# A change to a kernel

A Trainium2 kernel in raw Bass. Each change is traced through the code before it is run; then its result is given, and at the end why.

## The inputs

From the reference program:

~~~python
D_MODEL = 2048
BATCH = 1
SEQ = 256
DEPTH = 1
HEAD_DIM = 128
N_HEADS_SB = (D_MODEL // HEAD_DIM) // 2
N_HEADS_DSA = (D_MODEL // HEAD_DIM) - N_HEADS_SB
SB_WIDTH = N_HEADS_SB * HEAD_DIM
DSA_WIDTH = N_HEADS_DSA * HEAD_DIM
IDX_HEADS = 16
IDX_DIM = 64
TOPK_MAX = 256
ROPE_THETA = 500000.0
ROPE_FRACTION = 4
D_FF = 5504
CONV_WIDTH = 3
Q_BLOCK = 128
EPS = 1e-6
NEG_BIG = -1e30
COL_SIZES = (
    SB_WIDTH, SB_WIDTH, SB_WIDTH,
    DSA_WIDTH, HEAD_DIM, HEAD_DIM,
    IDX_HEADS * IDX_DIM, IDX_DIM,
    IDX_HEADS,
)
IN_COLS = sum(COL_SIZES)
SPLIT_POINTS = tuple(int(v) for v in np.cumsum(COL_SIZES)[:-1])
_first_inputs = first_inputs
_narrow_inputs = first_inputs
DEPTH_2 = 2
CHUNK = 64
A_HEADS = 6
A_DIM = A_HEADS * HEAD_DIM
B_HEADS = 6
B_Q_LORA = 512
B_KV_LORA = 256
B_NOPE = 128
B_ROPE = 64
B_V = 128
B_DIM = B_HEADS * B_V
ROPE_THETA_2 = 10000.0
C_HEADS = 4
C_QK = 64
C_V = 2 * C_QK
C_DIM = C_HEADS * C_V
REL_BUCKETS = 32
REL_MAX_DIST = 128
def setup_inputs(seed=0):
    out = dict(first_inputs(seed))
    for name, value in second_inputs(seed + 1).items():
        if name != "x":
            out[name + "_2"] = value
    return out
def setup_inputs(seed=0):
    import zlib
    import numpy as np
    out = dict(_drawn_inputs(seed))
    spreads = {}
    factors = {'norm_g_2': 8.0,
     'b_forget_2': 4.833,
     'mla_q_norm_g_2': 8.0,
     'w_uq_2': 4.701,
     'mla_kv_norm_g_2': 8.0,
     'w_ukv_2': 3.452,
     'lambda_q1_2': 8.0,
     'lambda_k1_2': 8.0,
     'lambda_q2_2': 64.0,
     'lambda_k2_2': 64.0,
     'diff_subln_g_2': 8.0,
     'rel_bias_2': 2.907,
     'final_norm_g_2': 8.795}
    for name, (base, spread) in spreads.items():
        noise = np.random.default_rng([zlib.crc32(name.encode()), seed]).standard_normal(out[name].shape)
        drawn = base * np.exp(spread * noise) if base else spread * noise
        out[name] = __import__('jax').numpy.asarray(drawn.astype(out[name].dtype))
    for name, factor in factors.items():
        out[name] = (out[name] * factor).astype(out[name].dtype)
    return out
~~~

## The kernel

This version passes the check below. Parts that the changes do not touch are left out, as marked.

~~~python
from contextlib import ExitStack
import numpy as np
import concourse.bass as bass
from concourse import mybir
F32 = mybir.dt.float32
F32R = mybir.dt.float32r
I32 = mybir.dt.int32
ALU = mybir.AluOpType
ACT = mybir.ActivationFunctionType
AX = mybir.AxisListType
P = 128
T = 256
# ... lines 13 to 22 left out
DFF = 5504
FT = DFF // P
# ... lines 25 to 37 left out
V_W = V_CB + 4 * 2 * FT
# ... lines 39 to 68 left out
def build_program(nc, x, c, positions, w_ada, b_ada, norm1_g, w_in, sb_norm_g, dsa_norm_g, w_out, norm2_g,
                  w_up, conv_w, conv_b, w_down, final_norm_g, norm_g_2, w_in_2, b_forget_2, mla_q_norm_g_2,
# ... lines 71 to 76 left out
    with ctx:
# ... lines 78 to 94 left out
        PV = sb("PV", V_W)
        MODC = sb("MODC", 96)
        BADA = sb("BADA", 96)
        SM = sb("SM", 388)
        PS = ctx.enter_context(nc.psum_tensor("PS", [P, 8, 512], F32))
        sems = {}
        def S(name):
            if name not in sems:
                sems[name] = ctx.enter_context(nc.semaphore(name))
            return sems[name]
# ... lines 105 to 116 left out
        ACTF = BIG[:, 0:FT * T].rearrange("p (k t) -> p k t", t=T)
        TAIL = BIG[:, FT * T:2 * W2]
# ... lines 119 to 122 left out
        SCOL = SM[:, 112:128]
# ... lines 124 to 140 left out
        def ge(eng, sem, v):
            if isinstance(v, int) and v <= 0:
                return
            eng.wait_ge(sem, v)
# ... lines 145 to 154 left out
            def add(self, name, k=1):
                self.n[name] = self.n.get(name, 0) + k
                return self.n[name]
# ... lines 158 to 191 left out
        first_pieces = [Piece(0, k, w_in[0], cols, 16, None, "first", 4 if 5 <= k <= 8 else 0)
# ... lines 193 to 199 left out
        for name, slots, chunks in (("w_in", 44, 11), ("w_out", 16, 0), ("w_up", 88, 0), ("w_down", FT, 0)):
# ... lines 201 to 230 left out
        def hi(act, gs, reg, per_slot, j, size):
# ... lines 232 to 234 left out
            ge(act, S("mm_done"), reg * 2 + (q - 3))
# ... lines 236 to 244 left out
        def three_terms(pe, parts, hi_at, lo_at, first, last):
# ... lines 246 to 252 left out
            for part in parts:
                term(part, 0, start=first and part[0] not in seen)
                seen.add(part[0])
                term(part, 1)
            pe.wait_ge(S("lo_done"), lo_at)
            left = [part[0] for part in parts]
            for part in parts:
                left.remove(part[0])
                mm = term(part, 2, stop=last and part[0] not in left)
            mm.then_inc(S("mm_done"), 1)
        wada_v = w_ada[0].rearrange("(p k) n -> p k n", k=KT)
        def ada_head(u):
            return isinstance(u, int) and u < 4
        def ada_done(u, kt):
            return u * 16 + (kt - 64)
        def ada_slot(u, kt):
            i = (u * KT + kt) % 12 if ada_head(u) else kt % 4
            return AD[:, i * 1024:(i + 1) * 1024] if i < 4 else BIG[:, 1024 * (i + 1):1024 * (i + 2)]
        def ada_load(sp, u, kt):
            t = u * KT + kt
            if ada_head(u) or isinstance(u, int) and u == 4 and kt < 4:
                ge(sp, S("ada_pe"), t - (11 if ada_head(u) else 3))
            else:
                ge(sp, S("ada_mac"), ada_done(u, kt) - 3)
            if ada_head(u):
                src = wada_v[:, kt, 0:4096].rearrange("p (v n) -> p v n", v=2)[:, :, 512 * u:512 * u + 512]
                dst = ada_slot(u, kt).rearrange("p (v n) -> p v n", v=2)
            else:
                dst = ada_slot(u, kt)
                src = wada_v[:, kt, u * 1024:u * 1024 + 1024] if isinstance(u, int) else \
                    wada_v[:, kt, bass.ds(u * 1024, 1024)]
            sp.dma_start(dst, src).then_inc(head_in[t % 12] if ada_head(u) else ada_in[kt % 4], 16)
        def ada_landed(eng, u, kt):
            if ada_head(u):
                t = u * KT + kt
                eng.wait_ge(head_in[t % 12], 16 * (t // 12 + 1))
            else:
                eng.wait_ge(ada_in[kt % 4], (u - 4) * 64 + 16 * (kt // 4 + 1))
        def ada_acc(u):
            if isinstance(u, int) and u == 8:
                return TAIL1[:, 1024:2048]
            if isinstance(u, int) and u in (5, 7):
                return B1[:, 0, VSB:VSB + 1024] if u == 5 else TAIL1[:, 0:1024]
            return WK[:, 2048:3072] if isinstance(u, int) and u in (1, 3) else ACC
        def ada_mac(dve, u, kt):
            w = ada_slot(u, kt)
            acc = ada_acc(u)
            ada_landed(dve, u, kt)
            if kt == 0:
# ... lines 302 to 308 stand in the diff
                dve.scalar_tensor_tensor(acc, w, CS[:, kt:kt + 1], acc, ALU.mult, ALU.add)\
                   .then_inc(S("ada_mac"), 1)
        def ada_reduce(pe, u, bank=7):
            pe.wait_ge(S("ada_mac"), ada_done(u, KT))
            if bank == 7:
                ge(pe, S("ada_out"), u * 1)
            for j in range(8):
                mm = pe.matmul(PS[:, bank, j:j + 1], ada_acc(u)[:, j * P:(j + 1) * P], ones[:, 0:1], start=True, stop=True)
            mm.then_inc(S("ada_red"), 1)
        def ada_matvec(pe, u, kt):
            ada_landed(pe, u, kt)
            if kt == 0:
                if u == 0:
                    pe.wait_ge(S("c_silu"), 1)
                    pe.wait_ge(S("kx_zero"), 1)
                ge(pe, S("ada_out"), u)
                pe.matmul(PS[:, 7, 0:T], KX[:, 0:P], KX[:, 0:T], start=True, stop=False)
            w = ada_slot(u, kt)
            col = CS[:, kt:kt + 1].broadcast_to((P, 32))
            for j in range(4):
                mm = pe.matmul(PS[32 * j:32 * j + 32, 7, 0:T], col, w[:, j * T:(j + 1) * T], start=False,
                               stop=kt == KT - 1)
            mm.then_inc(S("ada_pe"), 1)
        MODR = WK[:, 2048:2304]
        def ada_rows(dve, u):
            dve.wait_ge(S("ada_pe"), KT * (u + 1))
            dve.tensor_copy(MODR, PS[:, 7, 0:T]).then_inc(S("ada_rows"), 1)
        def ada_columns(pe, u):
            pe.wait_ge(S("ada_rows"), u + 1)
            for i in range(2):
                mm = pe.transpose(PS[:, 7, T + i * P:T + (i + 1) * P], MODR[:, i * P:(i + 1) * P], ident)
            mm.then_inc(S("ada_red"), 1)
        def ada_out(dve, u, bank=7):
            dve.wait_ge(S("ada_red"), u + 1)
            if ada_head(u):
                src = PS[:, 7, T:2 * T].rearrange("p (i v j z) -> p v j i z", i=2, v=2, j=2)
                for v in range(2):
                    mod, b = (t[:, 16 * v + 4 * u:16 * v + 4 * u + 4].rearrange("p (j i) -> p j i", i=2) for t in (MODC, BADA))
                    op = dve.tensor_tensor(mod, src[:, v, :, :, 0], b, ALU.add)
            else:
                sl = slice(u * 8, u * 8 + 8) if isinstance(u, int) else bass.ds(u * 8, 8)
                op = dve.tensor_tensor(MODC[:, sl], PS[:, bank, 0:8], BADA[:, sl], ALU.add)
            op.then_inc(S("ada_out"), 1)
        def ada_kts(part, s8):
            if part == 3:
                return range(12 + s8, 13 + s8) if s8 < 4 else range(0)
            return range(4 * part + s8 // 2, 4 * part + s8 // 2 + s8 % 2)
        def slot_of(ph, it, par, s):
            gs, reg = ph.g0 + ph.spc * par + s, it * (2 * ph.spc)
            return (gs + reg, 0) if isinstance(it, int) else (gs, reg)
        def chunk_sp(sp, ph, it, par, n=None, ada=None):
            n = n or ph.n
            for s in range(ph.spc):
                gs, reg = slot_of(ph, it, par, s)
                ge(sp, S("lo_done"), reg * 2 + 2 * (gs - 3))
# ... lines 364 to 401 left out
        def first_hooks(who, prep, lead=3):
            if who == "pe":
                return {gi: (lambda e, kp=gi + lead: prep(e, kp)) for gi in range(8 - lead)}
            return {gi: (lambda e, kp=gi: prep(e, kp)) for gi in range(8)}
        def slot_sp(sp, pc, gs, s):
            ge(sp, S("lo_done"), 2 * (gs - 3))
# ... lines 408 to 497 left out
        def piece_pe(pe, pc, after, stat=None):
# ... lines 499 to 571 left out
        def block2_input(eng, who, l, first=None, second=None, beside=None, stat=None, lat_stat=None):
            for i, pc in enumerate(pieces[l]):
# ... lines 574 to 579 left out
                if pc.k is not None:
# ... lines 581 to 585 left out
                    for gi, fn in ((first if pc.k == 0 else second if pc.k == 1 else None) or {}).items():
# ... lines 587 to 604 left out
        def kout(eng, who, name, w, kts, src, tally, macs=None, ring=8, wait=None, beside=None, second=None,
# ... lines 606 to 613 left out
            for i in range(2 * kts):
# ... lines 615 to 620 left out
                if who == "sp":
                    if j == 0:
                        ge(eng, S("lo_done"), 2 * (gs - 3))
                    eng.dma_start(raw_slot(gs)[:, j * GR:(j + 1) * GR],
                                  w[kt * P:(kt + 1) * P, c * GR:(c + 1) * GR]).then_inc(raw_in[gs % RAW], 16)
                elif who == "act":
                    if split:
                        if wait:
                            wait(eng, kt)
                        ge(eng, S("mm_done"), max(q - 3, 2 * g0 - 2))
# ... lines 631 to 664 left out
                                ada_mac(eng, *mac_of(IN_MACS + k))
                if beside and c == 1:
                    beside(eng, kt)
                if early and c == 0:
                    if ahead and n == 7:
                        early(eng, n, {"act": weight_hi, "dve": weight_lo}.get(who))
                    else:
                        early(eng, n)
        def last_two(pe, q, parts):
            def terms(k, t, last):
                bank, o, lh, ll, wh, wl = parts[k][t]
                pe.matmul(o, lh, wh, start=False, stop=False)
                pe.matmul(o, ll, wh, start=False, stop=False)
                return pe.matmul(o, lh, wl, start=False, stop=last)
            for pair in range(2):
                for k in range(2):
                    if pair == 0:
                        pe.wait_ge(S("hi_done"), q + k + 1)
                        pe.wait_ge(S("lo_done"), q + k + 1)
                    for t in (2 * pair, 2 * pair + 1):
                        mm = terms(k, t, k == 1)
                        if k == 1 and t < 3:
                            mm.then_inc(S("tile_done"), 1)
                    if pair == 1:
                        mm.then_inc(S("mm_done"), 1)
        def kout_add(eng, who, name, kts, c, tally, gated, gate_row=None, rows=64):
            q_end = 2 * place[name][0] + (c + 1) * kts
            def product_done(t):
                if c == 1 and t < 3:
                    eng.wait_ge(S("tile_done"), tally.add("td"))
                else:
                    eng.wait_ge(S("mm_done"), q_end)
            for t in range(4):
                i, n2, h = 4 * c + t, t // 2, t % 2
                col = c * 1024 + n2 * 512
                xs = Xv[:, h, col:col + 512]
                ps = PS[:, 4 * c + t, :]
                k = tally.add("add")
                if not gated:
                    if who == "dve":
                        product_done(t)
                        eng.tensor_tensor(xs, ps, xs, ALU.add).then_inc(S("x_add"), 1)
                    continue
                tmp = WK[:, (i % 4) * 512:(i % 4 + 1) * 512]
                if who == "dve":
                    product_done(t)
                    if i >= 4:
                        eng.wait_ge(S("x_add"), k - 4)
# ... lines 713 to 719 stand in the diff
        def rsqrt(dve, r, y, t, ms, chain):
            chain(dve.tensor_scalar(y.bitcast(I32), ms.bitcast(I32), -0.5, RSQRT_SEED, ALU.mult, ALU.add))
            for step in range(3):
                chain(dve.tensor_tensor(t, y, y, ALU.mult))
                chain(dve.scalar_tensor_tensor(t, t, -0.5, ms, ALU.mult, ALU.mult))
                if step < 2:
                    chain(dve.scalar_tensor_tensor(y, t, 1.5, y, ALU.add, ALU.mult))
            dve.scalar_tensor_tensor(r, t, 1.5, y, ALU.add, ALU.mult).then_inc(S("rm_r"), 1)
        def rms(eng, who, parts, widths, tally, chain=None):
            n = len(parts)
            sq = tally.add("rm_sq", n)
            k = tally.add("rm")
            s, ms, y, r, t = ST[:, 0:n], ST[:, 8:8 + n], ST[:, 16:16 + n], ST[:, 24:24 + n], STT_[:, 0:n]
            if who == "act":
                for i, (src, junk) in enumerate(parts):
                    eng.activation(junk, src, ACT.Square, accum_out=ST[:, i:i + 1]).then_inc(S("rm_sq"), 1)
            elif who == "dve":
                eng.wait_ge(S("rm_sq"), sq)
                i = 0
                while i < n:
                    j = i
                    while j < n and widths[j] == widths[i]:
                        j += 1
                    op = eng.tensor_scalar(ms[:, i:j], s[:, i:j], 1.0 / widths[i], EPS, ALU.mult, ALU.add)
                    i = j
                chain(op)
                rsqrt(eng, r, y, t, ms, chain)
                eng.wait_ge(S("rm_r"), k)
            return k
        def rms_x_squares(act, x0, c, junk):
            for i in range(4 * c, 4 * c + 4):
                n, h = i // 2, i % 2
                act.wait_ge(S("x_add"), x0 + i + 1)
                act.activation(junk(n, h), Xv[:, h, n * 512:(n + 1) * 512], ACT.Square,
                               accum_out=ST[:, 2 * n + h:2 * n + h + 1]).then_inc(S("rm_sq"), 1)
        def xn_junk(n, h):
            return XN[:, h, n * 512:(n + 1) * 512]
        def b1_junk(n, h):
            return B1[:, h, QSB + n * 512:QSB + (n + 1) * 512]
        def rms_x(eng, who, x0, tally, chain=None):
            sq = tally.add("rm_sq", 8)
            k = tally.add("rm")
            ms, y, r, t = ST[:, 8:10], ST[:, 16:18], ST[:, 24:26], STT_[:, 0:2]
            if who == "act":
                rms_x_squares(eng, x0, 1, xn_junk)
            elif who == "dve":
                eng.wait_ge(S("rm_sq"), sq)
                chain(eng.tensor_tensor(ST[:, 0:4], ST[:, 0:4], ST[:, 4:8], ALU.add))
                chain(eng.tensor_tensor(ST[:, 0:2], ST[:, 0:2], ST[:, 2:4], ALU.add))
                chain(eng.tensor_scalar(ms, ST[:, 0:2], 1.0 / D, EPS, ALU.mult, ALU.add))
                rsqrt(eng, r, y, t, ms, chain)
                eng.wait_ge(S("rm_r"), k)
            return k
        XN_PARTS = (slice(0, 512), slice(512, D))
        def prep_norm(eng, who, tally, chain=None, x0=None):
            if x0 is None:
                k = rms(eng, who, [(Xv[:, h, :], XN[:, h, :]) for h in range(2)], [D, D], tally, chain)
            else:
                k = rms_x(eng, who, x0, tally, chain)
            n = tally.add("xn")
            if who == "act":
                eng.wait_ge(S("rm_r"), k)
                for part in XN_PARTS:
                    eng.activation(XN[:, 0, part], Xv[:, 0, part], ACT.Copy, scale=ST[:, 24:25]).then_inc(S("xn_act"), 1)
            elif who == "dve":
                for part in XN_PARTS:
                    eng.tensor_scalar(XN[:, 1, part], Xv[:, 1, part], ST[:, 25:26], None, ALU.mult)\
                       .then_inc(S("xn_dve"), 1)
            elif who == "pe":
                eng.wait_ge(S("xn_act"), 2 * n - 1)
                eng.wait_ge(S("xn_dve"), 2 * n - 1)
        def xn_rest(pe, n):
            pe.wait_ge(S("xn_act"), 2 * n)
            pe.wait_ge(S("xn_dve"), 2 * n)
        def prep_w_in(who, tally):
            def go(eng, kp):
                if who == "pe":
                    if kp < 7:
                        ge(eng, S("h_dve"), kp)
# ... lines 799 to 812 stand in the diff
        def prep_x(who, l, scale, tally):
            x0 = 8 + 8 * l
            def go(eng, kp):
                if who == "pe":
                    eng.wait_ge(S("x_add"), x0 + 2 * (kp // 2 + 1))
                    if kp in (2, 3):
                        eng.wait_ge(S("h_dve"), tally.at("ts") - 1)
                if who == "act" and kp == 4:
                    eng.wait_ge(S("mm_done"), 2 * place[f"w_in_2{l}"][0])
                turn_split(eng, who, kp, tally, lambda j, h: Xv[:, h, (2 * kp + j) * P:(2 * kp + j + 1) * P],
                           scale, None, X_BANKS[kp], TAIL[:, 0:1024])
            return go
        def early_x(who, l, prep, add):
            at = {"pe": (2, 4, 6, 8), "dve": (4, 6, 8, 10), "act": (5, 7, 9, 11)}[who]
            def go(eng, kt):
                if who == "dve" and kt == 1:
                    add(eng)
                for kp in range(4):
                    if kt == at[kp]:
                        prep(eng, kp)
            return go
        def late_x(who, prep, add=None):
            at = {"pe": {1: (4,), 2: (5, 6), 3: (7,)}, "dve": {3: (4,), 4: (5,), 5: (6,), 6: (7,)},
                  "act": {4: (4,), 5: (5,), 6: (6,), 7: (7,)}}[who]
            hooks = {gi: (lambda e, kps=kps: [prep(e, kp) for kp in kps]) for gi, kps in at.items()}
            if who == "dve":
                hooks[2] = add
            return hooks
        def turn_split(eng, who, kp, tally, src, scale, bias, bank=None, ft=None, dst=None, low="pool"):
            t0 = tally.at("ts")
            tally.add("ts")
            pb = PS[:, 4 + t0 % 4 if bank is None else bank, :]
            if who == "pe":
                if bank is None:
                    ge(eng, S("h_dve"), t0 - 3)
                for j in range(2):
                    for h in range(2):
                        mm = eng.transpose(pb[:, (2 * j + h) * P:(2 * j + h + 1) * P], src(j, h), ident)
                mm.then_inc(S("h_tr"), 1)
                return
            f = (WK if ft is None else ft)[:, (t0 % 2) * 512:(t0 % 2 + 1) * 512]
            hh, hl = dst or (HH[:, kp * 512:(kp + 1) * 512], HLO[:, kp * 512:(kp + 1) * 512])
            if who == "dve":
                eng.wait_ge(S("h_tr"), t0 + 1)
                ge(eng, S("h_lo"), t0 - 1)
                for j in range(2):
                    kt = 2 * kp + j
                    op = eng.tensor_scalar(f[:, j * T:(j + 1) * T], pb[:, j * T:(j + 1) * T], scale(kt),
# ... lines 861 to 866 left out
            if who == low:
                eng.wait_ge(S("h_act"), t0 + 1)
                eng.tensor_tensor(hl, f, hh.bitcast(F32), ALU.subtract).then_inc(S("h_lo"), 1)
        def input_norm(who, l, tally, chain=None):
# ... lines 871 to 895 left out
            def bias_pe(eng):
                eng.wait_ge(S("rel_in"), 32)
                eng.wait_ge(S("h_dve"), tally.at("ts"))
# ... lines 899 to 917 left out
        def turn(eng, who, jobs, tally, bank=None):
            for src, dst, nj, scale in jobs:
# ... lines 920 to 923 left out
                if who == "pe":
                    if bank is None:
                        ge(eng, S("tr_act" if m % 2 == 0 else "tr_dve"), m // 2 - 1)
                    else:
                        ge(eng, S("tr_act"), (m + 1) // 2)
                        ge(eng, S("tr_dve"), m // 2)
# ... lines 930 to 948 left out
        def turned(eng, tally):
            m = tally.at("tr")
            ge(eng, S("tr_act"), (m + 1) // 2)
            ge(eng, S("tr_dve"), m // 2)
# ... lines 953 to 961 left out
        def softmax_steps(eng, who, jobs, tally, chain=None, banks=None):
# ... lines 963 to 975 left out
            def pe_scores(i):
# ... lines 977 to 979 left out
                ge(eng, S("sm_lg"), 2 * m)
# ... lines 981 to 987 left out
            def pe_turn(i):
                job, m, b = each(i)
                if job["form"] == "first":
# ... lines 991 to 996 left out
                ge(eng, S("sm_pt_out"), u)
# ... lines 998 to 1000 left out
            def pe_pv(i):
                job, m, b = each(i)
                if job["form"] == "first":
# ... lines 1004 to 1006 left out
                ge(eng, S("sm_o_out"), u)
# ... lines 1008 to 1016 left out
            def dve_logits(i):
                job, m, b = each(i)
                eng.wait_ge(S("sm_s"), m + 1)
                ge(eng, S("sm_p"), 2 * (m - 1))
# ... lines 1021 to 1026 left out
            def act_exp(i):
                job, m, b = each(i)
                if m > 1:
                    eng.wait_ge(S("sm_ri"), m if job["form"] == "first" and m - 2 >= base else m - 1)
# ... lines 1031 to 1035 left out
            def act_pt(i):
                job, m, b = each(i)
                if job["form"] == "first":
# ... lines 1039 to 1041 left out
                ge(eng, S("sm_o"), u - 1)
                eng.activation(PT[u % 2], bank(1)[:, 0:384], ACT.Copy).then_inc(S("sm_pt_out"), 1)
            def dve_recip(i):
                job, m, b = each(i)
                eng.wait_ge(S("sm_p"), 2 * (m + 1))
                if job["form"] == "plain":
                    ge(eng, S("sm_o_out"), m - 1)
# ... lines 1049 to 1065 left out
            def dve_out(i):
                job, m, b = each(i)
                if job["form"] == "first":
# ... lines 1069 to 1100 left out
        CONV = PV[:, V_CB:V_CB + 8 * FT].rearrange("p (r v f) -> p r v f", r=4, v=2)
# ... lines 1102 to 1104 left out
        def up_pe(pe, it, par, nt, stat=None, after=None, ada=None):
            cn = it * 2 + par
            for s in range(up.spc):
                gs, reg = slot_of(up, it, par, s)
                for j in range(2):
                    q, gi = 2 * gs + j, 2 * s + j
                    if gi == 0:
                        ge(pe, S("ff_conv"), cn - 1)
# ... lines 1113 to 1134 left out
        def ffn_act_tap2(act, it, par, nt):
# ... lines 1136 to 1138 left out
            ge(act, S("ff_out"), cn * 1)
# ... lines 1140 to 1163 left out
        def ffn_pool_taps(pool, cn, nt):
            f = slice(2 * cn, 2 * cn + nt) if isinstance(cn, int) else bass.ds(cn * 2, nt)
            ge(pool, S("ff_conv"), cn * 1)
            pool.tensor_copy(WCOL[:, 0:8 * nt].rearrange("p (r v f) -> p r v f", r=4, v=2), CONV[:, :, :, f])\
                .then_inc(S("ff_wcol"), 1)
        GROW2 = [AD[:, 0:1024], WK[:, 2048:3072]]
        GATE_AT = (32, 80)
        GTMP = TR0[0:KT, 20:20 + P]
        CTMP = TR0[0:12, 20:20 + P]
        def gate_row_out(eng, who, z):
            if who == "pe":
                eng.wait_ge(S("ada_out"), 12 if z else 6)
                if z == 0:
                    ge(eng, S("t1_out"), sum(t < GATE_PE for t in TURN_AT))
                eng.transpose(PS[0:KT, 7 - z, 0:P], MODC[:, GATE_AT[z]:GATE_AT[z] + KT], ident).then_inc(S("gr_turn"), 1)
            elif who == "act":
                eng.wait_ge(S("gr_turn"), z + 1)
                eng.activation(GTMP, PS[0:KT, 7 - z, 0:P], ACT.Copy).then_inc(S("gr_tmp"), 1)
            else:
                eng.wait_ge(S("gr_tmp"), z + 1)
                eng.dma_start(gate_dram[z].ap(), GTMP).then_inc(S("gr_dram"), 16)
                eng.wait_ge(S("gr_dram"), 16 * (z + 1))
        def gate_row_in(sp, z, c, dst):
            row = gate_dram[z].ap().rearrange("(c k) p -> c (k p)", c=2)[c:c + 1, :]
            sp.dma_start(dst, row.broadcast_to((P, 1024))).then_inc(S("gr_row"), 16)
        UPN = 22
        def run_up(eng, who, prep, stat=None):
            def pair(it, pars, ada=None, stat=None, gate=False):
                for par in pars:
                    cn = it * 2 + par
                    first = isinstance(it, int) and cn == 0
                    n = 256 if isinstance(it, int) and cn == UPN - 1 else None
                    pit, ppar = before_of(it, par)
                    pc = None if first else (it * 2 + (par - 1))
                    if who == "sp":
                        chunk_sp(eng, up, it, par, n, ada)
                    elif who == "pe":
                        if first:
                            for kp in range(3):
                                prep(eng, kp)
                        up_pe(eng, it, par, 2 if n is None else 1, stat if first else None,
                              first_hooks(who, prep) if first else {0: lambda e: gate_row_out(e, who, 1)} if gate and par else None,
                              ada)
                    elif who == "act":
                        chunk_act(eng, up, it, par, n, first_hooks(who, prep) if first else {
                            4: lambda e: (gate_row_out(e, who, 1) if gate and par else None,
                                          ffn_act_tap2(e, pit, ppar, 2)), 7: lambda e: ffn_act_silu(e, pc, 2)})
                    elif who == "dve":
                        hook = first_hooks(who, prep) if first else {
                            6: lambda e: ffn_dve_taps(e, pit, ppar, 2)}
# ... lines 1214 to 1226 stand in the diff
            pair(10, (0, 1), gate=True)
            if who == "act":
                ffn_act_tap2(eng, 10, 1, 1)
                ffn_act_silu(eng, 21, 1)
            elif who == "dve":
                ffn_dve_gate(eng, 20, 2)
                ffn_dve_taps(eng, 10, 1, 1)
            elif who == "pool":
                ffn_pool_taps(eng, 21, 1)
        def b1(h, col, n=P):
            return B1[:, h, col:col + n]
        def pair_view(t):
            return t.rearrange("p (a n) -> p a n", a=2)
        HF, LF = SPARE[:, 0:2 * D], SPARE[:, 2 * D:4 * D]
        SBZ = [WK[:, 768 * i:768 * (i + 1)] for i in range(4)]
        SBE = [t[:, 768 * i:768 * (i + 1)] for t in (HF, LF) for i in range(2)]
        SBS = float(HD) ** -0.5
        SB_Z, SB_S = (4, 6, 0, 2), (4, 6, 4, 6)
        def sb_z_pe(pe, hp):
            if hp == 0:
                pe.wait_ge(S("t1_out"), len(TURN_AT))
                evicted(pe, first_pieces[8])
                pe.wait_ge(S("sm_lg"), 16)
                pe.wait_ge(S("sm_pt_out"), 8)
            elif hp == 1:
                pe.wait_ge(S("sm_o_out"), 8)
            elif hp == 2:
                pe.wait_ge(S("ev_act"), WEV1)
                pe.wait_ge(S("ev_dve"), WEV1)
            for a in range(2):
                h = 2 * hp + a
                pe.matmul(PS[:, SB_Z[hp] + a, 0:T], b1(0, KSB + h * P), B1[:, 0:2, QSB + h * P:QSB + (h + 1) * P],
                          start=True, stop=True)
                mm = pe.matmul(PS[:, SB_Z[hp] + a, T:384], b1(1, KSB + h * P), b1(1, QSB + h * P), start=True, stop=True)
            mm.then_inc(S("sb_z"), 1)
        def sb_suffix_pe(pe, hp):
            pe.wait_ge(S("sb_sp"), hp + 1)
            if hp < 2:
                pe.wait_ge(S("ds_turned"), 2 * hp + 2)
                if hp:
                    pe.wait_ge(S("ada_out"), 8)
            else:
                pe.wait_ge(S("sb_arg"), hp - 1)
            for a in range(2):
                o = PS[:, SB_S[hp] + a, :]
                sp_ = SBE[hp][:, 384 * a:384 * (a + 1)]
                pe.matmul(o[:, 0:384], CST[:, C_U:C_U + P], sp_, start=True, stop=False)
                mm = pe.matmul(o[:, P:T], ones, sp_[:, T:384], start=False, stop=True)
# ... lines 1275 to 1329 left out
        def ds_norm(eng, who, tally, chain=None):
# ... lines 1331 to 1364 left out
        def ix_pe(pe, gi):
            hf, heads = IXG[gi]
            ge(pe, S("ix_relu"), gi)
# ... lines 1368 to 1374 left out
        def ix_act(act, gi):
            act.wait_ge(S("ix_mm"), gi + 1)
            ge(act, S("ix_used"), gi - 1)
            act.activation(RL[:, gi % 2, :].rearrange("p (a n) -> p a n", a=2), PS[:, 4:6, :], ACT.Relu,
                           scale=1.0 / 32).then_inc(S("ix_relu"), 1)
        def ix_dve(dve, gi, part, chain):
# ... lines 1381 to 1383 left out
            ge(dve, S("ix_used"), gi)
# ... lines 1385 to 1431 left out
        def reduce1(pe, u):
            ge(pe, S("t1_out"), sum(t < REDUCE_AT[u] for t in TURN_AT))
            ada_reduce(pe, u)
        def turn1(eng, who, k):
            src, dst, nj = turn_jobs1()[k]
            if who == "pe":
# ... lines 1438 to 1441 left out
                ge(eng, S("t1_out"), k)
# ... lines 1443 to 1467 left out
        def block1_beside(eng, who, tally, chain=None):
# ... lines 1469 to 1505 left out
            out0 = 2 * place["w_out"][0]
# ... lines 1507 to 1523 left out
        def stick_breaking_rest(eng, who, tally, chain=None):
# ... lines 1525 to 1647 left out
        def diff_jobs(l):
            jobs = []
            for i in range(4):
                for s in range(2):
                    r = slice(64 * s, 64 * s + 64)
                    job = dict(qk=lambda hf, i=i, r=r: [(part(CQ, 4, i, hf, r), upto(CQ, 4, 4 + i, hf, r))],
                               mask=lambda hf, b, i=i: right(CB[:, i, :], hf), scale=0.125,
                               v=lambda kb, i=i: b2(kb, CV + i * P), put=B2[:, :, CQ + i * P:CQ + (i + 1) * P],
                               form=("first", "second")[s], paired=True)
# ... lines 1657 to 1703 left out
        def block2_beside(eng, who, l, tally, chain=None):
# ... lines 1705 to 1718 left out
            for kp in range(3):
                at({"pe": 24, "dve": 27, "act": 28}[who] + kp, lambda kp=kp: latent_split(eng, who, l, kp, tally))
# ... lines 1721 to 1756 left out
        def scale_row(eng, who, l, tally):
            if who == "pe":
                eng.wait_ge(S("osc_diag"), l + 1)
                eng.wait_ge(S("h_dve"), tally.at("ts"))
# ... lines 1761 to 1770 left out
        def block2_tail(eng, who, l, tally, chain=None):
# ... lines 1772 to 1796 left out
        def latent_split(eng, who, l, kp, tally):
# ... lines 1798 to 1800 left out
            turn_split(eng, who, kp, tally, lambda j, h: b2(h, col(2 * kp + j)), sc, None,
                       dst=tuple(t[:, kp * 512:(kp + 1) * 512] for t in (LATHI, LATLO)))
        def latent_norm(eng, part, l, tally, chain=None):
# ... lines 1804 to 1822 left out
        def diff_norm(eng, who, l, tally, chain=None):
# ... lines 1824 to 1839 left out
        def _(sp):
# ... lines 1841 to 1864 left out
            kout(sp, "sp", "w_out", w_out[0], 16, None, ty, macs=MAC_OUT, order=W_OUT_ORDER, early=gate1_in)
            run_up(sp, "sp", None)
            def rows_for_block2(sp, i):
                if i != 7:
                    return
                sp.wait_ge(S("ada_red"), 12)
# ... lines 1871 to 1880 left out
            kout(sp, "sp", "w_down", w_down[0], FT, None, ty, early=rows_for_block2)
# ... lines 1882 to 1884 left out
            sp.wait_ge(S("st_hi"), 16 + 2 * FT + 32 + 17)
# ... lines 1886 to 1893 left out
        def _(act):
# ... lines 1895 to 1913 left out
            act.dma_start(rows[0:2 * FT, 1, :], conv_b[0].rearrange("(r x) -> r x", x=P)).then_inc(S("set_late"), 16)
            for i in range(3):
                act.dma_start(rows[0:2 * FT, 2 + i, :], conv_w[0, i].rearrange("(r x) -> r x", x=P))\
# ... lines 1917 to 1924 left out
            prep = prep_w_in("act", ty)
# ... lines 1926 to 1943 left out
            kout(act, "act", "w_out", w_out[0], 16, merged1_src, ty, order=W_OUT_ORDER, ahead=(0, 1, 8, 9),
# ... lines 1945 to 1947 left out
            act.wait_ge(S("scol"), 5)
            run_up(act, "act", prep_turn("act", None, None, ty))
            prep = prep_x("act", 0, None, ty)
            kout(act, "act", "w_down", w_down[0], FT, ffn_src, ty,
                 wait=lambda e, kt: e.wait_ge(S("ff_out"), kt // 2 + 1), beside=early_x("act", 0, prep, None))
            for l in range(2):
                block2_input(act, "act", l, first=late_x("act", prep), second=input_norm("act", l, ty, chain),
# ... lines 1955 to 1964 left out
        def _(dve):
# ... lines 1966 to 2023 left out
            prep = prep_w_in("dve", ty)
            for s in range(4):
# ... lines 2026 to 2038 left out
                dve.scalar_tensor_tensor(SCOL[:, 4 * s:4 * s + 4], MODC[:, 16 + 4 * s:20 + 4 * s], 1.0,
                                         PV[:, V_N1 + 4 * s:V_N1 + 4 * s + 4], ALU.add, ALU.mult).then_inc(S("scol"), 1)
                dve.wait_ge(S("scol"), s + 1)
# ... lines 2042 to 2045 left out
                    later_parameters()
            head_mac(dve, 21)
            for q in (22, 23):
                head_lo(dve, q)
                head_mac(dve, q)
            dve.wait_ge(S("rel_w"), 16)
            block1_input(dve, "dve", block1_beside(dve, "dve", ty, chain))
            stick_breaking_start(dve, "dve", ty)
            def add_out(e, kt):
                if kt == 1:
                    kout_add(e, "dve", "w_out", 16, 0, ty, True, GROW1, 32)
                if kt == 6:
                    ada_out(e, 8, 1)
            kout(dve, "dve", "w_out", w_out[0], 16, merged1_src, ty, macs=MAC_OUT, beside=add_out, order=W_OUT_ORDER,
                 ahead=(0, 1, 8, 9), early=stick_breaking_rest(dve, "dve", ty, chain))
            kout_add(dve, "dve", "w_out", 16, 1, ty, True, GROW1, 32)
            ada_out(dve, 9, 2)
            dve.wait_ge(S("ada_out"), 10)
            dve.scalar_tensor_tensor(SCOL, MODC[:, 64:80], 1.0, PV[:, V_N2:V_N2 + 16], ALU.add, ALU.mult)\
               .then_inc(S("scol"), 1)
            dve.wait_ge(S("scol"), 5)
            dve.wait_ge(S("x_add"), 8)
            prep_norm(dve, "dve", ty, chain, x0=0)
            run_up(dve, "dve", prep_turn("dve", lambda kt: SCOL[:, kt:kt + 1], lambda kt: MODC[:, 48 + kt:49 + kt], ty))
            ffn_dve_gate(dve, 21, 1)
            prep = prep_x("dve", 0, lambda kt: PV[:, V_NG + kt:V_NG + kt + 1], ty)
            kout(dve, "dve", "w_down", w_down[0], FT, ffn_src, ty,
                 beside=early_x("dve", 0, prep, lambda e: kout_add(e, "dve", "w_down", FT, 0, ty, True, GROW2)))
            add = lambda e: kout_add(e, "dve", "w_down", FT, 1, ty, True, GROW2)
            for l in range(2):
                block2_input(dve, "dve", l, first=late_x("dve", prep, add), second=input_norm("dve", l, ty, chain),
                             beside=block2_beside(dve, "dve", l, ty, chain))
                prep = prep_x("dve", 1, lambda kt: PV[:, V_NG + 16 + kt:V_NG + 17 + kt], ty)
                first = lambda e, l=l: kout_add(e, "dve", f"w_out_2{l}", 16, 0, ty, False)
                add = lambda e, l=l: kout_add(e, "dve", f"w_out_2{l}", 16, 1, ty, False)
                kout(dve, "dve", f"w_out_2{l}", w_out_2[l], 16, merged2, ty, beside=early_x("dve", 1, prep, first) if l == 0
                     else lambda e, kt, first=first: first(e) if kt == 1 else None,
                     early=block2_tail(dve, "dve", l, ty, chain))
            add(dve)
            dve.wait_ge(S("x_add"), 32)
            rms_x(dve, "dve", 24, ty, chain)
            dve.wait_ge(S("fin_in"), 32)
            for i in range(4):
                h, o = i // 2, (i % 2) * 1024
                dve.scalar_tensor_tensor(Xv[:, h, o:o + 1024], Xv[:, h, o:o + 1024], ST[:, 24 + h:25 + h],
                                         WK[:, o:o + 1024], ALU.mult, ALU.mult).then_inc(S("y_done"), 1)
        @block.gpsimd
        def _(pool):
# ... lines 2094 to 2112 stand in the diff
                rp = CST[:, C_ROPE:C_ROPE + P].rearrange("p (h i) -> p h i", h=2)
                evicted(pool, pieces[l][1])
                chain(rope(pool, chain, B2, BKR, 1, 64, 0, 32, rp[:, :, 0:32], rp[:, :, 32:64], WK[:, 1536:1792]))
                for z in range(2):
                    op = pool.tensor_copy(KXv[:, :, 64 * z:64 * z + 64], B2[:, :, BKR:BKR + 64])
                op.then_inc(S("rope_k"), 1)
                pool.wait_ge(S("sm_o_out"), outputs(8 + 20 * l + 12))
                pool.wait_ge(S("silu"), 6 * l + 3)
                pool.tensor_tensor(AD[:, 1024:2560], tiles2(AQ, 6, 0, 6), tiles2(AG, 6, 0, 6), ALU.mult).then_inc(S("gated2"), 1)
                pool.wait_ge(S("silu"), 6 * l + 6)
                pool.tensor_tensor(AD[:, 2560:4096].rearrange("p (z n) -> p z n", z=2), B2[:, :, BCQ:BCQ + 768],
                                   tiles2(AG, 6, 6, 6).rearrange("p (z n) -> p z n", z=2), ALU.mult).then_inc(S("gated2"), 1)
        @block.tensor
        def _(pe):
            ty = Tally()
            for kt in range(8):
                ada_matvec(pe, 0, kt)
            pe.wait_ge(S("set_in"), 16 * NSET)
            rows = BIG[:, 2 * D:2 * D + 6 * P].rearrange("p (t x) -> p t x", t=6)
            pe.transpose(PS[:, 6, 0:V_CB], rows[0:V_CB, 0, :], CST[0:V_CB, C_ID:C_ID + V_CB])
            pe.transpose(PS[:, 4, 384:480], rows[0:96, 5, :], CST[0:96, C_ID:C_ID + 96]).then_inc(S("par_mm"), 1)
            for kt in range(8, 13):
                ada_matvec(pe, 0, kt)
            prep_norm(pe, "pe", ty)
            xn_rest(pe, 1)
            pe.wait_ge(S("par_out"), 1)
            prep = prep_w_in("pe", ty)
            def later_parameters():
                pe.wait_ge(S("set_late"), 16 * NLATE)
                for i in range(4):
                    pe.transpose(PS[:, 5, 86 * i:86 * i + 86], rows[0:86, i + 1, :], CST[0:86, C_ID:C_ID + 86])
                pe.matmul(PS[0:4, 4, 0:REL], TR0[0:32, 20:24], WK[0:32, 2304:2304 + REL], start=True, stop=True)\
                  .then_inc(S("par_mm"), 1)
            prep(pe, 0)
            for kt in range(13, KT):
                ada_matvec(pe, 0, kt)
            ada_columns(pe, 0)
            for s in range(4):
                prep(pe, 2 * s + 1)
                for i in range(6):
                    head_pe(pe, 6 * s + i)
                    if s == 0 and i == 1:
                        later_parameters()
                    if s == 0 and i == 3:
                        pe.wait_ge(S("rel_t"), 1)
                        pe.wait_ge(S("lam_row"), 1)
                        pe.wait_ge(S("h_dve"), 2)
                        pe.matmul(PS[:, 6, 480:482], ones[0:1, :], TR0[0:1, 28:30], start=True, stop=True)\
# ... lines 2161 to 2175 left out
            kout(pe, "pe", "w_out", w_out[0], 16, None, ty, beside=reduce_8, order=W_OUT_ORDER,
# ... lines 2177 to 2181 left out
            run_up(pe, "pe", prep_turn("pe", None, None, ty), stat=ty.at("ts"))
            keep_busy(pe, 7, 5)
            pe.wait_ge(S("ff_conv"), UPN)
            stat = ty.at("ts")
            prep = prep_x("pe", 0, None, ty)
            kout(pe, "pe", "w_down", w_down[0], FT, None, ty, beside=early_x("pe", 0, prep, None))
            for l in range(2):
                base = ty.at("ts") + 4
                block2_input(pe, "pe", l, first=late_x("pe", prep), second=input_norm("pe", l, ty),
                             beside=block2_beside(pe, "pe", l, ty), stat=stat, lat_stat=lambda base=base: base)
                stat = ty.at("ts")
# ... lines 2193 to 2195 left out
_NAMES = ["x", "c", "positions", "w_ada", "b_ada", "norm1_g", "w_in", "sb_norm_g", "dsa_norm_g", "w_out", "norm2_g",
          "w_up", "conv_w", "conv_b", "w_down", "final_norm_g", "norm_g_2", "w_in_2", "b_forget_2", "mla_q_norm_g_2",
# ... lines 2198 to 2212 left out
~~~

## The check

Each version is built for the chip and then run in the instruction-level simulator with its race detector on. The run must end, and the outputs must be finite and agree with the reference within bounds. A version can fail by a data race, a semaphore race, a deadlock, NaN or inf, wrong values, a read of memory that it has not written, or a refusal by the build. The simulator fills memory that was never written with NaN and refuses most reads of bytes that still belong to an earlier tile. The race detector takes semaphore waits and drains, with what follows from them, as order. Queue order serves between TensorE's matmuls and transposes, except in the row-tile case below; on another engine it does not order a compute instruction's write after an earlier compute instruction's read, whatever the distance. It also counts as data races, when nothing orders them, two engines on one PSUM bank and 32-partition quadrant, reads included; two matmuls from different row tiles of one tiling mode into one bank and quadrant; and two Pool instructions in which different Q7 cores both read or both write the same 16 partitions, the cores being counted from each operand's start partition. A wait on an engine's compute instruction covers its earlier compute instructions. Most reads of SBUF or PSUM bytes last written under another tensor's name are refused, padding included.

## Change 1, to the kernel above

~~~diff
--- before.py
+++ after.py
@@ -302,7 +302,7 @@
                 if not isinstance(u, int):
                     ge(dve, S("ada_red"), u * 1)
                 elif u != 8:
-                    ge(dve, S("ada_red"), 7 if u == 9 else u - 1)
+                    ge(dve, S("ada_red"), 7 if u == 9 else u if u > 9 else u - 1)
                 dve.tensor_scalar(acc, w, CS[:, 0:1], None, ALU.mult).then_inc(S("ada_mac"), 1)
             else:
                 dve.wait_ge(S("ada_mac"), ada_done(u, kt))
@@ -713,7 +713,6 @@
                     eng.wait_ge(S("gr_row"), rows)
                     row = gate_row[c][:, n2 * 512:(n2 + 1) * 512]
                     eng.tensor_tensor(tmp, ps, row, ALU.mult).then_inc(S("x_gated"), 1)
-                elif who == "pool":
                     eng.wait_ge(S("x_gated"), tally.add("gated"))
                     eng.tensor_tensor(xs, xs, tmp, ALU.add).then_inc(S("x_add"), 1)
         RSQRT_SEED = 1597463007.0
@@ -799,14 +798,14 @@
                     else:
                         eng.wait_ge(S("ada_out"), 4)
                 turn_split(eng, who, kp, tally, lambda j, h: XN[:, h, (2 * kp + j) * P:(2 * kp + j + 1) * P],
-                           lambda kt: SCOL[:, kt:kt + 1], lambda kt: MODC[:, kt:kt + 1], 6 if kp < 7 else 7)
+                           lambda kt: SCOL[:, kt:kt + 1], lambda kt: MODC[:, kt:kt + 1], 6 if kp < 7 else 7, low="dve")
             return go
         def prep_turn(who, scale, bias, tally):
             def go(eng, kp):
                 if who == "pe" and kp == 2:
                     xn_rest(eng, 2)
                 turn_split(eng, who, kp, tally, lambda j, h: XN[:, h, (2 * kp + j) * P:(2 * kp + j + 1) * P], scale, bias,
-                           low="dve" if kp == 0 else "pool")
+                           low="dve")
             return go
         X_BANKS = [0, 1, 0, 1, 4, 5, 6, 7]
         assert all(place[f"w_in_2{l}"][1] % 2 == 1 for l in range(2))
@@ -1214,13 +1213,10 @@
                         if not (isinstance(it, int) and cn < 2):
                             hook[1] = lambda e: ffn_dve_gate(e, it * 2 + (par - 2), 2)
                         chunk_dve(eng, up, it, par, n, hook, ada)
-                    elif who == "pool" and first:
-                        for kp in range(8):
-                            prep(eng, kp)
-                    elif who == "pool":
+                    elif who == "pool" and not first:
                         ffn_pool_taps(eng, pc, 2)
             pair(0, (0, 1), stat=stat)
-            with eng.Fori(0, 2) as i:
+            for i in range(2):
                 for part in range(4):
                     pair(i * 4 + (part + 1), (0, 1), ada=(i + 10, part))
             pair(9, (0, 1))
@@ -2094,19 +2090,11 @@
             ty = Tally()
             chain = Chain(pool, S("pool_chain"))
             pool.memset(KX[:, :], 0.0).then_inc(S("kx_zero"), 1)
-            prep = prep_w_in("pool", ty)
-            for kp in range(8):
-                prep(pool, kp)
-            prep = prep_turn("pool", None, None, ty)
-            for z in range(2):
-                kout_add(pool, "pool", "w_out", 16, z, ty, True)
-            run_up(pool, "pool", prep)
-            kout_add(pool, "pool", "w_down", FT, 0, ty, True)
+            ty.add("ts", 16)
+            run_up(pool, "pool", None)
             for l in range(2):
                 prep = prep_x("pool", l, None, ty)
                 for kp in range(8):
-                    if kp == 4 and l == 0:
-                        kout_add(pool, "pool", "w_down", FT, 1, ty, True)
                     prep(pool, kp)
                 for kp in range(3):
                     latent_split(pool, "pool", l, kp, ty)
~~~

### Trace

1. The diff, in order.
   - `ada_mac`: for an integer `u > 9` the `ada_red` wait becomes `u`. It touches ACC and semaphore `ada_red`.
   - `kout_add`: the Pool branch is folded into the DVE branch. It touches WK tmp, Xv, `x_gated`, `x_add`, and the tally `gated`.
   - `prep_w_in`: `low="dve"`, so the subtraction into HLO moves from Pool to DVE (`h_act`, `h_lo`).
   - `prep_turn`: `low="dve"` for all eight kp instead of kp 0 only.
   - `run_up`: Pool does nothing in the first chunk, and `Fori(0, 2)` becomes a Python `range(2)`.
   - Pool program: the `prep_w_in` calls, the `prep_turn` calls and four `kout_add` calls go. `ty.add("ts", 16)` stands in their place, then `run_up(pool, "pool", None)`.

2. `ada_mac`. Before, u came from `i + 10` as a register and took `ge(dve, S("ada_red"), u * 1)`, so 10 and 11. Now u is the integer 10 or 11, and `u if u > 9` gives 10 and 11 again. u = 9 still gives 7, u = 8 is skipped, and u = 5 gives 4. `ada_acc(10)` matches none of 8, 5, 7, 1, 3 and returns ACC, as the register did. `ada_load` with u = 10 fails `u == 4` and takes the `ada_mac` wait. `ada_out` uses `slice(80, 88)`. Same values, closed.

3. The unrolled loop. `it` is 1 to 4 for i = 0 and 5 to 8 for i = 1, and `pair(9)` and `pair(10)` follow. `slot_of` for an integer returns `(gs + reg, 0)`. In `chunk_sp`, `reg * 2 + 2 * (gs - 3)` has the same sum either way. The DVE hook test `isinstance(it, int) and cn < 2` now sees cn = 2 at the earliest, so the gate for chunk 0 is still issued. Bodies of `chunk_act`, `before_of` and `ffn_act_tap2` are partly left out. The printed lines give equal numbers.

4. `kout_add` on DVE. For c = 0, t = 0: the product goes into tmp and raises `x_gated` to 1, DVE waits for 1 (`tally.add("gated")` starts at 1), then adds into xs and raises `x_add` to 1. For c = 1, t = 0: i = 4, k = 5, and the wait for `x_add` 1 covers the earlier read of tmp slot 0. The last gated call, w_down c = 1, t = 3, has k = 16, `x_gated` 16 and `x_add` 16. All gated increments of `x_add` now come from one engine, which also makes the later ungated ones. The read of tmp follows a semaphore wait; the Trainium skill's Vector page says that the engine's own per-op DRAIN does not make a read after write on one engine safe. Closed.

5. Can DVE stall in `turn_split` with `low = "dve"`? It waits for `h_act` at t0 + 1, and ACT raises that in its own hook. In `run_up`, kp = gi on both engines. ACT's conversion at gi waits for `mm_done` q - 3, which needs groups up to q - 4 only. Their low parts DVE has already issued, for example group 0 for gi = 4. PE's transposes for kp = gi were issued at gi - 3, and the `h_dve` count they need is from earlier kp. No cycle appears. The hooks of `head_pe` and ACT in the w_in head are left out, so that part is not settled by print.

6. `h_lo` changes owner at t0 = 16. `ty.add("ts", 16)` matches 8 + 8 skipped calls, so Pool's first `prep_x` waits `h_act` 17. ACT's conversion follows DVE's write of f for t0 = 16, which stands behind DVE's increment for t0 = 15. A wait on an engine's compute instruction covers its earlier compute instructions, so the increments are ordered.

7. Which waits went away with the Pool calls? Before, Pool passed `h_act` waits for eight turns of w_in, then `x_gated` waits for eight tiles of w_out, then the turns of w_up, before it entered the chunks. Now its program is `memset(KX)`, a tally addition, then `run_up`.

8. Pool inside `run_up`, first trip. `pair(0, (0, 1))`: par = 0 gives cn = 0, `first` is true, and nothing is issued. par = 1 gives cn = 1, pc = 0 * 2 + 0 = 0, and `ffn_pool_taps(pool, 0, 2)` runs. Its only wait is `ge(pool, S("ff_conv"), cn * 1)` with cn = 0, and `ge` has `if isinstance(v, int) and v <= 0: return`. So no wait is issued. The next instruction is `pool.tensor_copy(WCOL..., CONV[:, :, :, 0:2])`.

9. Who writes CONV, and when? `CONV = PV[:, V_CB:V_CB + 8 * FT]`. conv_b and conv_w are loaded by ACT's DMAs into `rows` with increments of `set_late`. PE's `later_parameters` waits `S("set_late"), 16 * NLATE` and transposes four 86-column blocks into PSUM bank 5, and a copy on another engine brings them to PV. GpSimd cannot read PSUM (the Trainium skill's PSUM page), so Pool is not the writer. PE reaches those transposes in the head of w_in at s = 0, i = 1, after `prep_norm` and twenty `ada_matvec` steps.

10. Does any order tie that write to Pool's read? Pool's queue before the copy holds only the memset, which waits for nothing. PE waits for `kx_zero`, but this orders the memset before PE, not PE before the copy. The old `h_act` and `x_gated` waits supplied the missing edge. The read of PV columns therefore precedes their write with nothing between them, and it takes bytes not yet written, since the DMA and the head must run first.

11. Later trips. cn = 1 waits `ff_conv` 1, cn = 10 waits 10, and cn = 21 waits 21. Chunk 0's convolution lies well behind the parameters, so only the copy for cn = 0 is exposed. That copy would carry NaN into WCOL for channel tiles 0 and 1, which would spread through the convolution if the run went so far.

12. Weighing. The renumbered wait, the DVE additions and the unrolling close. The unguarded Pool copy of CONV is certain on every schedule: an unordered read against the later write of PV. The same access also reads unwritten bytes, so a NaN or an unwritten-read report is the rival label. The forecast is a data race on PV.

Verdict before the run: it fails with a data race (chance of passing: 4 in 100).

### Result

The version read memory that it had not written, or went out of bounds.

~~~text
RuntimeError: Attempt to read data for sbuf tensor PV (id: 22) accessed memory that's uninitialized
~~~

## Trying a fix

Steps 8 to 10 found it: the uninitialized read of PV is the `ffn_pool_taps` copy of CONV for cn = 0, which no wait precedes. Pool must regain the order the deleted turns gave; `h_act` 16 was their last wait. Later chunks already wait for `ff_conv`.

~~~diff
--- before.py
+++ after.py
@@ -2091,5 +2091,5 @@
             chain = Chain(pool, S("pool_chain"))
             pool.memset(KX[:, :], 0.0).then_inc(S("kx_zero"), 1)
-            ty.add("ts", 16)
+            pool.wait_ge(S("h_act"), ty.add("ts", 16))
             run_up(pool, "pool", None)
             for l in range(2):
~~~

`ty.add` returns 16, so Pool enters `run_up` only after ACT's sixteenth turn, where the old Pool program also stood. That turn needs DVE's work in the first w_up chunk, behind the parameter stage, and nothing printed there needs a Pool copy first, so no cycle is expected. Further `h_act` increments follow the counted ones on ACT. The remaining risk is a hidden fault in the additions, the DVE subtractions or the unrolled loop, whose neighbours are partly left out. Chance of passing: 80 in 100.

The patched version passed the check.

The run confirms that Pool's first copy needed an order after the parameter stage; the patched version was not run on a chip. The patch cures the fault: `h_act` 16 comes later than PV alone needs, but it is the last wait that stood before this copy in the old Pool program. ACT's wait for DVE in `turn_split` is left out, so the forecast's link from ACT's sixteenth turn to DVE is likely only. The write of PV stands in left-out lines too, so that `h_act` 16 follows it is borne out by the run and not by the printed code.

## Why change 1 failed

The rule is that a wait leaves with the work that carried it, and that `ge` issues none for an integer count of 0 or less. Before the change, Pool's own `h_act` and `x_gated` waits protected the copy. Which engine brings the parameters to PV is left out; DVE is likely. A chip would be harmed too: the Trainium skill's overview page says engines run in parallel unless a semaphore orders them, so Pool could copy stale convolution parameters for channel tiles 0 and 1.

The trace in hindsight. Steps 8 to 10 reached the real read, and step 11 correctly limited the exposure to `cn` = 0. The wrong step is 12, which put the "unordered read against the later write of PV" first and called the unwritten read "the rival label". It assumed, without comparing when each fault is met, that the race report would come before the memory check.

Step 10 already held the answer: "Pool's queue before the copy holds only the memset", and the bytes are "not yet written". The copy therefore executes while those columns are still unwritten, and the check refuses it at the read itself.

The race named in step 12 is the same missing edge, not a second fault, and the patched version orders it with the `h_act` wait.

To carry over. When work is moved off an engine, list the waits that leave with it and find that engine's next reads and writes, checking for a `ge` whose first value is 0. If nothing holds a read back and the first write of its bytes comes only after much other work, as here, forecast an unwritten read before a race.
